# A change to a kernel

A Trainium2 kernel in Tile for eight cores. Each change is traced through the code before it is run; then its result is given, and at the end why.

## The inputs

From the reference program:

~~~python
D_MODEL = 1024
BATCH = 1
SEQ = 256
DEPTH = 1
HEAD_DIM = 64
ROPE_THETA = 10000.0
NORM_EPS = 1e-6
NEG = -1e30
NSA_HEADS = 12
NSA_KV_GROUPS = 3
NSA_HPG = NSA_HEADS // NSA_KV_GROUPS
CMP_BLOCK = 32
CMP_STRIDE = 16
CMP_HIDDEN = 256
SLC_BLOCK = 64
SLC_TOPK = 16
WIN_SIZE = 512
SLC_Q_BLOCK = 64
WIN_Q_BLOCK = 128
DIL_PAIRS = ((128, 1), (512, 4), (2048, 16))
DIL_GROUPS = len(DIL_PAIRS)
DIL_HPG = 4
DIL_HEADS = DIL_GROUPS * DIL_HPG
DIL_NKEYS = max(w // d + 1 for w, d in DIL_PAIRS)
DIL_Q_BLOCK = 128
D_FF = 4 * D_MODEL
Q_A_COLS = NSA_HEADS * HEAD_DIM
KV_A_COLS = NSA_KV_GROUPS * HEAD_DIM
GATE_A_COLS = 3 * NSA_HEADS
QKV_B_COLS = DIL_HEADS * HEAD_DIM
IN_SIZES = (Q_A_COLS, KV_A_COLS, KV_A_COLS, KV_A_COLS, KV_A_COLS, KV_A_COLS, KV_A_COLS,
            GATE_A_COLS, QKV_B_COLS, QKV_B_COLS, QKV_B_COLS, D_MODEL, D_MODEL)
IN_COLS = sum(IN_SIZES)
SPLIT_POINTS = tuple(int(c) for c in np.cumsum(IN_SIZES)[:-1])
_drawn_inputs = setup_float32
def setup_float32(seed: int = 0) -> dict:
    key = jax.random.key(0)
    ks = jax.random.split(key, 21)
    L = DEPTH
    def nrm(k, shape, scale):
        return scale * jax.random.normal(k, shape, jnp.float32)
    def gain(k, n):
        return 1.0 + 0.02 * jax.random.normal(k, (L, n), jnp.float32)
    return {
        "x": jax.random.normal(ks[0], (BATCH, SEQ, D_MODEL), jnp.float32),
        "norm1_g": gain(ks[1], D_MODEL),
        "w_in": nrm(ks[2], (L, D_MODEL, IN_COLS), D_MODEL ** -0.5),
        "q_norm_a": gain(ks[3], HEAD_DIM),
        "k_norm_cmp": gain(ks[4], HEAD_DIM),
        "k_norm_slc": gain(ks[5], HEAD_DIM),
        "k_norm_win": gain(ks[6], HEAD_DIM),
        "cmp_k_pos": nrm(ks[7], (L, CMP_BLOCK, HEAD_DIM), 0.2),
        "cmp_k_w1": nrm(ks[8], (L, CMP_BLOCK * HEAD_DIM, CMP_HIDDEN), (CMP_BLOCK * HEAD_DIM) ** -0.5),
        "cmp_k_w2": nrm(ks[9], (L, CMP_HIDDEN, HEAD_DIM), CMP_HIDDEN ** -0.5),
        "cmp_v_pos": nrm(ks[10], (L, CMP_BLOCK, HEAD_DIM), 0.2),
        "cmp_v_w1": nrm(ks[11], (L, CMP_BLOCK * HEAD_DIM, CMP_HIDDEN), (CMP_BLOCK * HEAD_DIM) ** -0.5),
        "cmp_v_w2": nrm(ks[12], (L, CMP_HIDDEN, HEAD_DIM), CMP_HIDDEN ** -0.5),
        "q_norm_b": gain(ks[13], HEAD_DIM),
        "k_norm_b": gain(ks[14], HEAD_DIM),
        "w_o_a": nrm(ks[15], (L, Q_A_COLS, D_MODEL), Q_A_COLS ** -0.5),
        "w_o_b": nrm(ks[16], (L, DIL_HPG * HEAD_DIM, D_MODEL), (DIL_HPG * HEAD_DIM) ** -0.5),
        "w_out": nrm(ks[17], (L, D_MODEL, D_MODEL), D_MODEL ** -0.5),
        "norm2_g": gain(ks[18], D_MODEL),
        "w_up": nrm(ks[19], (L, D_MODEL, D_FF), D_MODEL ** -0.5),
        "w_down": nrm(ks[20], (L, D_FF, D_MODEL), D_FF ** -0.5),
    }
def setup_float32(seed=0):
    import zlib
    import numpy as np
    out = dict(_drawn_inputs(seed))
    spreads = {}
    factors = {'norm1_g': 8.0,
     'q_norm_a': 8.0,
     'k_norm_cmp': 21.825,
     'k_norm_slc': 8.0,
     'k_norm_win': 8.0,
     'cmp_k_pos': 4.916,
     'q_norm_b': 8.0,
     'k_norm_b': 8.0,
     'norm2_g': 9.471,
     'cmp_v_pos': 6.636}
    for name, (base, spread) in spreads.items():
        noise = np.random.default_rng([zlib.crc32(name.encode()), seed]).standard_normal(out[name].shape)
        drawn = base * np.exp(spread * noise) if base else spread * noise
        out[name] = __import__('jax').numpy.asarray(drawn.astype(out[name].dtype))
    for name, factor in factors.items():
        out[name] = (out[name] * factor).astype(out[name].dtype)
    return out
def setup_inputs():
    return {k: jnp.asarray(v).astype(jnp.bfloat16) for k, v in setup_float32(0).items()}
~~~

## The kernel

This version passes the check below. Parts that the changes do not touch are left out, as marked.

~~~python
import numpy as np
import ml_dtypes
import concourse.bass as bass
from concourse import mybir
BF = mybir.dt.bfloat16
F16 = mybir.dt.float16
F32 = mybir.dt.float32
ALU = mybir.AluOpType
ACTF = mybir.ActivationFunctionType
AX = mybir.AxisListType
EPS = 1e-6
NEG = -1e30
# ... lines 13 to 24 left out
T_E = 1024
T_CM = T_E + 128
# ... lines 27 to 29 left out
def _tables():
    bf = ml_dtypes.bfloat16
    half = 32
    inv = 10000.0 ** (-np.arange(half, dtype=np.float64) / half)
    tok = np.arange(128)[:, None] + 128 * np.arange(2)[None, :]
    ang = tok[:, :, None] * inv
    cos, sin = np.cos(ang), np.sin(ang)
    t16 = np.zeros((128, 128 + 256), np.float16)
    t16[:, 0:128] = np.eye(128)
    cs = np.stack([np.concatenate([cos, cos], -1), np.concatenate([-sin, sin], -1)], 1)
    t16[:, 128:] = cs.reshape(128, 256)
    idb = np.eye(128).astype(bf)
    cend = 16 * np.arange(15) + 31
    angc = np.tile(cend, 3)[:, None] * inv
    tc32 = np.zeros((45, 132), np.float32)
    tc32[:, 0:64] = 8 * np.concatenate([np.cos(angc), np.cos(angc)], -1)
# ... lines 46 to 52 stand in the diff
        qt = 128 * (t // 16) + 16 * c + t % 16
        d = qt[:, None] - keys[None, :]
        masks = [d >= 0, (d >= 0) & (d <= 128), (d >= 0) & (d % 4 == 0), (d >= 0) & (d % 16 == 0)]
        for i, m in enumerate(masks):
# ... lines 57 to 65 stand in the diff
        gb[qt < 31, :, 0] = NEG
        t32[c, :, T_GB:T_GB + 9] = gb.reshape(32, 9)
    return t16, idb, tc32, t32.astype(bf), sel.astype(bf)
def kernel(tc, ins, outs):
    nc = tc.nc
    x = ins["x"][0]
    out = outs[0][0]
    w_in = ins["w_in"][0].rearrange("(k p) c -> p k c", p=128)
    t16_np, idb_np, tc32_np, t32_np, sel_np = _tables()
    t16_d = nc.inline_tensor(t16_np, name="t16_d")
    idb_d = nc.inline_tensor(idb_np, name="idb_d")
    tc32_d = nc.inline_tensor(tc32_np, name="tc32_d")
# ... lines 78 to 80 left out
    with tc.sbuf_pool(name="sb", bufs=1) as sb, tc.psum_pool(name="ps", bufs=1) as pp:
        def st(shape, dt, name):
            return sb.tile(shape, dt, name=name, tag=name)
        def pw(shape, dt, name):
            return pp.tile(shape, dt, name=name, tag="w", bufs=4)
        def pt(shape, dt, name):
            return pp.tile(shape, dt, name=name, tag="t", bufs=2)
        def pg(shape, dt, name):
            return pp.tile(shape, dt, name=name, tag="g", bufs=1)
        def pc(shape, dt, name):
            return pp.tile(shape, dt, name=name, tag="c", bufs=1)
        idb = st([128, 128], BF, "idb")
        x_sb = st([128, 2, 1024], BF, "x_sb")
        wv = st([128, 8, 256], BF, "wv")
        wk = st([128, 8, 256], BF, "wk")
        wq = st([128, 8, 256], BF, "wq")
        w1 = st([64, 2, 32, 32], BF, "w1")
# ... lines 98 to 107 stand in the diff
        wg = st([128, 8, 36], BF, "wg")
        wga = st([128, 8, 256], BF, "wga")
# ... lines 110 to 112 left out
        wout = st([128, 8, 128], BF, "wout")
        wup = st([128, 8, 512], BF, "wup")
        wdn = st([128, 4, 1024], BF, "wdn")
        vall = st([128, 8, 390], F16, "vall")
        kall = st([128, 8, 3, 128], F16, "kall")
        qz = st([128, 2, 8, 96], F16, "qz")
        gall = st([64, 8, 45], F16, "gall")
        yall = [st([128, 8, 128], BF, f"yall{i}") for i in range(2)]
# ... lines 121 to 127 stand in the diff
        zb = st([128, 512], BF, "zb")
        epsb = st([128, 1], F32, "epsb")
        eps64 = st([128, 1], F32, "eps64")
        vs = st([128, 3, 2, 65], F16, "vs")
        vall5 = vall[:].rearrange("p r (i b d) -> p r i b d", i=3, b=2)
# ... lines 133 to 139 stand in the diff
        nc.vector.memset(zb[:], 0.0)
# ... lines 141 to 155 stand in the diff
                v = base_lo + e * 192 + (pid // 4) * (base_hi - base_lo)
                v = v + (pid // 5 + pid // 6 + pid // 7) * (step_hi - 192)
                if fix7:
                    v = v - (pid // 7) * fix7
# ... lines 160 to 170 stand in the diff
            nc.vector.memset(vs[:, :, :, 64:65], 1.0)
            nc.vector.memset(w2b[:], 0.0)
            def warm(n):
                wps = pw([128, 512], F32, "wps")
                for _ in range(n):
                    nc.tensor.matmul(wps[:], zb[:, 0:128], zb[:], start=True, stop=True)
            def hold(ap):
# ... lines 178 to 183 stand in the diff
            xTs = []
            for b in range(2):
                xT = pt([128, 8, 128], BF, "xT")
                for k in range(8):
                    nc.tensor.transpose(xT[:, k, :], x_sb[:, b, 128 * k:128 * k + 128], idb[:])
                xTs.append(xT)
                if b == 0:
# ... lines 191 to 211 stand in the diff
                for k in range(8):
                    nc.tensor.matmul(psc[:, 128 * b:128 * b + 128], wkc[:, k, :], hT[:, k, 128 * b:128 * b + 128], start=k == 0, stop=k == 7)
            def proj(ps, w, b):
                for k in range(8):
                    nc.tensor.matmul(ps[b][:], hT[:, k, 128 * b:128 * b + 128], w[:, k, 0:192], start=k == 0, stop=k == 7)
            def project(w, name):
                ps = [pw([128, 192], F32, f"{name}{b}") for b in range(2)]
                for b in range(2):
# ... lines 220 to 225 stand in the diff
                nc.tensor.matmul(rbp[:, b, :], ones[:], dgr[:, b, :], start=True, stop=True)
            proj_c(0)
            proj_c(1)
            cosT = t16[:, 128:256].rearrange("p (b d) -> p b d", b=2)
            sinT = t16[:, 256:384].rearrange("p (b d) -> p b d", b=2)
            id16 = t16[:, 0:128]
            Ct = st([128, 2, 2, 64], F16, "Ct")
            Stt = st([128, 2, 2, 64], F16, "Stt")
            def tables(j):
                nc.gpsimd.tensor_tensor(Ct[:, j], cosT, gsb[:, j:j + 1, :].broadcast_to([128, 2, 64]), ALU.mult)
                nc.gpsimd.tensor_tensor(Stt[:, j, :, 0:32], sinT[:, :, 0:32], gsb[:, j:j + 1, 32:64].broadcast_to([128, 2, 32]), ALU.mult)
                nc.gpsimd.tensor_tensor(Stt[:, j, :, 32:64], sinT[:, :, 32:64], gsb[:, j:j + 1, 0:32].broadcast_to([128, 2, 32]), ALU.mult)
            tables(1)
            tables(0)
            class Heads:
                def __init__(self, ps, nm):
# ... lines 242 to 248 stand in the diff
                    nc.scalar.activation(self.raw[:, b], self.ps[b][:].rearrange("p (i d) -> p i d", i=3), ACTF.Copy, scale=rr[:, b:b + 1])
                def squares(self, b):
# ... lines 251 to 258 stand in the diff
                    raw = self.raw
                    nc.vector.tensor_tensor(ta[:], raw[:, b], Ct[:, j, b:b + 1, :].broadcast_to([128, 3, 64]), ALU.mult)
                    nc.vector.tensor_tensor(tb[:, :, 0:32], raw[:, b, :, 32:64], Stt[:, j, b:b + 1, 0:32].broadcast_to([128, 3, 32]), ALU.mult)
                    nc.vector.tensor_tensor(tb[:, :, 32:64], raw[:, b, :, 0:32], Stt[:, j, b:b + 1, 32:64].broadcast_to([128, 3, 32]), ALU.mult)
                    self.t[b] = (ta, tb)
                def join(self, b):
                    ta, tb = self.t[b]
# ... lines 266 to 275 stand in the diff
            K.squares(1)
            K.norms()
            K.rotate(1, 0)
            K.rotate(1, 1)
# ... lines 280 to 290 stand in the diff
            for b in range(2):
                nc.gpsimd.tensor_tensor(
                    hTo[:, :, b, :], hT[:].rearrange("p k (b t) -> p k b t", b=2)[:, :, b, bass.ds(pidg * 16, 16)],
                    rbo[:, b:b + 1, :].broadcast_to([128, 8, 16]), ALU.mult)
            K.join(1)
            kn = st([128, 3, 2, 64], F16, "kn")
            for b in range(2):
                K.scale(kn, b)
            psq = project(wq, "psq")
            kTp = pt([128, 3, 128], F16, "kTp")
# ... lines 301 to 303 left out
            kT = st([128, 3, 128], F16, "kT")
            Q = Heads(psq, "q")
            Q.evac(0)
            Q.squares(0)
            Q.evac(1)
# ... lines 309 to 319 stand in the diff
                Q.scale(qn, b)
            for b in range(2):
                nc.scalar.activation(vs[:, :, b, 0:64], psv[b][:].rearrange("p (i d) -> p i d", i=3), ACTF.Copy, scale=rr[:, b:b + 1])
            E32 = t32[:, T_E:T_E + 128]
# ... lines 324 to 330 stand in the diff
                    for e in range(2):
                        nc.tensor.transpose(qTp[64 * e:64 * e + 64, i, b, :], qn[:, i, b, :], id16)
            qT = st([128, 8, 3, 2, 16], F16, "qT")
            for i in range(3):
                eng = nc.vector.tensor_copy if i != 1 else nc.scalar.copy
                eng(qT[:, :, i].rearrange("p s b t -> p b s t"), qTp[:, i].rearrange("p b (s t) -> p b s t", s=8))
            for hf in range(2):
                cc.remote_dma_broadcast_einops(
                    qz[64 * hf:64 * hf + 64, hf], qT[64 * hf:64 * hf + 64].rearrange("p s i b t -> p (s i b t)"),
                    remote_sem=sq, rearrange="R p (S f) -> S p R f")
            cc.remote_dma_broadcast_einops(vall[:], vs[:].rearrange("p i b d -> p (i b d)"), remote_sem=sv, repeat="R p f -> S p R f")
# ... lines 342 to 349 stand in the diff
            hps = pc([64, 4, 15], F32, "hps")
            for t in range(32):
                for kv in (1, 0):
# ... lines 353 to 358 stand in the diff
            z = st([64, 45], F32, "z")
            nc.scalar.activation(z[:], hf2[:, 0:45], ACTF.Identity, bias=hb[:])
# ... lines 361 to 363 left out
            nc.vector.tensor_tensor(z2[:], zc[:], zc[:], ALU.mult)
            nc.vector.tensor_scalar(z2[:], z2[:], 0.044715, 1.0, ALU.mult, ALU.add)
            nc.vector.tensor_tensor(z2[:], z2[:], zc[:], ALU.mult)
            thz = st([64, 45], F32, "thz")
            nc.scalar.activation(thz[:], z2[:], ACTF.Exp, scale=-2 * 0.7978845608028654)
            nc.scalar.activation(thz[:], thz[:], ACTF.Ln, bias=1.0)
            nc.scalar.activation(thz[:], thz[:], ACTF.Exp, scale=-1.0)
            ge = st([64, 45], F16, "ge")
            nc.vector.tensor_tensor(ge[:], z[:], thz[:], ALU.mult)
            cc.remote_dma_broadcast_einops(gall[:], ge[:], remote_sem=sg, repeat="R p f -> S p R f")
            hold(wga[0:1, 0, 128:129])
            nc.sync.dma_start(out=wga[:, :, 128:256], in_=w_in[:, :, bass.ds(5284 + pid * 128, 128)])
            nc.sync.dma_start(out=wga[:, :, 0:128], in_=w_in[:, :, bass.ds(4260 + pid * 128, 128)])
            woa = ins["w_o_a"][0]
# ... lines 378 to 381 left out
                )
# ... lines 383 to 388 stand in the diff
            nc.gpsimd.tensor_tensor(Sc[:, 0:32], tcc[:, 64:96], kncb[:, 32:64], ALU.mult)
            nc.gpsimd.tensor_tensor(Sc[:, 32:64], tcc[:, 96:128], kncb[:, 0:32], ALU.mult)
            P = st([128, 9, 256], BF, "P")
            PT = st([128, 9, 2, 128], BF, "PT")
            nm = st([128, 9], F32, "nm")
            nmp = st([128, 2], F32, "nmp")
            qf = qz[:].rearrange("p b r f -> p b (r f)")
            cc.wait_inc(sk, 16, acquire=[kall[:]])
            cc.wait_inc(sq, 32, acquire=[qz[:]])
            SD = []
            for half in range(2):
                n = 2 - half
                S = pw([128, n, 256], F32, "SD")
                nc.tensor.matmul(S[:], E32, t32[:, 256 + 512 * half:256 + 512 * half + 256 * n].rearrange("p (n k) -> p n k", n=n),
# ... lines 403 to 412 left out
            def score(g):
                S = pw([128, 2, 256], F32, "S")
                nc.tensor.matmul(S[:], E32, t32[:, 0:256].unsqueeze(1).broadcast_to([32, 2, 256]), start=True, stop=False, skip_group_check=True)
                for b in range(2):
                    for kd in range(2):
                        nc.tensor.matmul(S[:, kd, 128 * b:128 * b + 128], qf[:, b, 128 * g:128 * g + 128], kall[:, 4 + kd, g, :],
                                         start=False, stop=b == 1 and kd == 1, skip_group_check=True)
                SN.append(S)
            def top(g):
                nc.vector.tensor_reduce(nm[:, 2 * g:2 * g + 2], SN[g][:], AX.X, ALU.max, negate=True)
            def expo(g, kd):
                u = 2 * g + kd
                nc.scalar.activation(P[:, u, :], SN[g][:, kd, :], ACTF.Exp, bias=nm[:, u:u + 1])
            def turn(u0, n):
                pT = pt([128, n, 2, 128], BF, "pT")
                for u in range(n):
                    for b in range(2):
                        nc.tensor.transpose(pT[:, u, b, :], P[:, u0 + u, 128 * b:128 * b + 128], idb[:])
                return pT
            def unturn(eng, u0, n, pT):
                eng(PT[:, u0:u0 + n], pT[:])
            def values(g):
                O = pw([128, 2, 65], F32, "O")
                for kd in range(2):
                    for b in range(2):
                        nc.tensor.matmul(O[:, kd, :], PT[:, 2 * g + kd, b, :], vall5[:, 4 + kd, g, b, :],
                                         start=kd == 0 and b == 0, stop=b == 1, skip_group_check=True)
                return O
            def weights(g, O):
                nc.vector.scalar_tensor_tensor(cf[:, g, :], thn3[:, g, 1:3], 1.0, O[:, :, 64], ALU.add, ALU.mult)
                nc.vector.reciprocal(cf[:, g, :], cf[:, g, :])
# ... lines 444 to 462 stand in the diff
            rdd = st([128, 1], F32, "rdd")
            ssc = st([45, 1], F32, "ssc")
            rsc = st([45, 1], F32, "rsc")
            kcr = st([45, 128], F32, "kcr")
            ka = st([45, 64], F32, "ka")
            kb = st([45, 64], F32, "kb")
            kcn = st([45, 64], F16, "kcn")
            vcb = st([45, 3, 64], BF, "vcb")
            kcTs = st([64, 45], F16, "kcTs")
# ... lines 472 to 474 left out
            cfc = st([128, 3], F32, "cfc")
# ... lines 476 to 480 left out
            gz = st([128, 2, 256], F32, "gz")
            tha = st([128, 2, 256], F32, "tha")
            score(0)
            score(1)
            for half in range(2):
                nc.vector.tensor_reduce(nmp[:, half:half + 1], SD[half][:].rearrange("p n k -> p (n k)"), AX.X, ALU.max, negate=True)
            nc.vector.tensor_tensor(nm[:, 6:7], nmp[:, 0:1], nmp[:, 1:2], ALU.min)
            for half in range(2):
# ... lines 489 to 508 stand in the diff
                for k in range(8):
                    nc.tensor.matmul(
                        gns[32 * h:32 * h + 32, :].rearrange("p (g j) -> p g j", g=3),
# ... lines 512 to 538 stand in the diff
            Od = pw([128, 65], F32, "Od")
            for h in range(4):
                for gp in range(3):
                    for b in range(2):
# ... lines 543 to 569 stand in the diff
            combine(1, O1)
            pcT = pt([45, 128], BF, "pcT")
            nc.tensor.transpose(pcT[:], Pc[:].rearrange("p g c -> p (g c)"), idb[:])
            nc.scalar.copy(PcT[:], pcT[:])
            weights(2, O2)
            combine(2, O2)
# ... lines 576 to 581 stand in the diff
                nc.tensor.transpose(yTp[:], y[:, 2 * pr:2 * pr + 2].rearrange("p i d -> p (i d)"), idb[:])
                if pr == 0:
                    nc.scalar.copy(yT[:, pr], yTp[:])
                else:
                    nc.vector.tensor_copy(yT[:, pr], yTp[:])
# ... lines 587 to 602 stand in the diff
            xTo = st([128, 256], F32, "xTo")
            g2f = st([128, 1], F32, "g2f")
            xTg = st([128, 256], F32, "xTg")
            nc.scalar.copy(xTo[:], xoT[:])
            nc.scalar.copy(g2f[:], g2[:])
            nc.scalar.activation(xTg[:], xTo[:], ACTF.Copy, scale=g2f[:])
            warm(2)
# ... lines 610 to 616 left out
            cc.wait_inc(sy[0], 16, acquire=[yall[0][:]])
# ... lines 618 to 620 left out
            cc.wait_inc(sy[1], 16, acquire=[yall[1][:]])
            for b in range(2):
# ... lines 623 to 631 left out
                cc.remote_dma_broadcast_einops(mall[b][:], mT[:, b], remote_sem=sm[b], repeat="R p f -> S p R f")
# ... lines 633 to 635 left out
            for b in range(2):
                bt = slice(128 * b, 128 * b + 128)
                cc.wait_inc(sm[b], 16, acquire=[mall[b][:]])
# ... lines 639 to 641 left out
                nc.vector.scalar_tensor_tensor(x2g[:, b], psX[:], g2f[:], xTg[:, bt], ALU.mult, ALU.add)
                cc.remote_dma_broadcast_einops(h2all[b][:], x2g[:, b], remote_sem=sh[b], repeat="R p f -> S p R f")
                nc.vector.tensor_tensor(x2s[:, b], psX[:], xTo[:, bt], ALU.add)
            for b in range(2):
                cc.remote_dma_broadcast_einops(x2o[b][:], x2s[:, b], remote_sem=sx[b], rearrange="R p (S f) -> S p R f")
            hold(wdn[0:1, 0, 0:1])
            nc.sync.dma_start(out=wdn[:], in_=wdnv)
            bsp = pc([128, 128], F32, "bsp")
            E2 = t32[:, T_E2:T_E2 + 128]
            nc.tensor.matmul(bsp[:], E2, E2, start=True, stop=True)
            bs = st([128, 128], F32, "bs")
            nc.scalar.copy(bs[:], bsp[:])
            warm(4)
# ... lines 655 to 661 stand in the diff
                    cc.wait_inc(sx[b], 16, acquire=[x2o[b][:]])
                    nc.tensor.transpose(x2t[:, b, :], x2o[b][:].rearrange("p n t -> p (n t)"), idb[:])
                nc.vector.tensor_copy(x2k[:], x2t[:])
                for b in range(2):
                    nc.scalar.activation(junk[:, 0:128], x2k[:, b], ACTF.Square, accum_out=ss2[:, b:b + 1])
            def residual_end():
                sp2 = pc([128, 2], F32, "sp2")
                nc.tensor.matmul(sp2[:], bs[:], ss2[:], start=True, stop=True)
                nc.vector.tensor_scalar(r2[:], sp2[:], 1.0 / 1024, EPS, ALU.mult, ALU.add)
                nc.vector.reciprocal(r2[:], r2[:])
            uT = st([128, 4, 256], BF, "uT")
            for b in range(2):
                bt = slice(128 * b, 128 * b + 128)
                cc.wait_inc(sh[b], 16, acquire=[h2all[b][:]])
                for mp in range(2):
                    psU = pw([128, 2, 128], F32, "psU")
                    for mm in range(2):
                        m = 2 * mp + mm
                        for k in range(8):
                            nc.tensor.matmul(psU[:, mm, :], wup[:, k, 128 * m:128 * m + 128], h2all[b][:, k, :], start=k == 0, stop=k == 7)
# ... lines 682 to 710 stand in the diff
~~~

## The check

Each version is built for the chip and then run in the instruction-level simulator with its race detector on. The run must end, and the outputs must be finite and agree with the reference within bounds. A version can fail by a data race, a semaphore race, a deadlock, NaN or inf, wrong values, a read of memory that it has not written, or a refusal by the build. The simulator fills memory that was never written with NaN and refuses most reads of bytes that still belong to an earlier tile. Tile gives a tile its slot at its first write; tiles of one tag take their slots in the order in which the code first writes them, while other ready work may be reordered; a deadlock over slots is found when the kernel is built.

## Change 1, to the kernel above

~~~diff
--- before.py
+++ after.py
@@ -46,7 +46,7 @@
     tc32[:, 64:128] = 8 * np.concatenate([-np.sin(angc), np.sin(angc)], -1)
     tc32[:, 128:131] = 1.0 * (np.arange(45)[:, None] // 15 == np.arange(3)[None, :])
     t32 = np.zeros((8, 32, T_W), np.float32)
-    sel = np.zeros((8, 5, 256), np.float32)
+    sel = np.zeros((8, 3, 256), np.float32)
     keys = np.arange(256)
     for c in range(8):
         t = np.arange(32)
@@ -57,9 +57,9 @@
             t32[c, :, 256 * i:256 * i + 256] = np.where(m, 0.0, NEG)
         t32[c, :, T_E:T_E + 128] = np.tile(np.eye(32), (1, 4))
         t32[c, 0:16, T_E2:T_E2 + 128] = np.tile(np.eye(16), (1, 8))
-        sel[c, 0 if c < 4 else 1, 0:128] = 1.0
-        kt = 4 if c < 4 else (2 if c == 4 else 3)
-        sel[c, kt, 128:256] = 8.0
+        sel[c, 0 if c < 4 else 1, 0:128] = 0.125
+        kt = 2 if c < 4 else (0 if c == 4 else 1)
+        sel[c, kt, 128:256] = 1.0
         cm = np.where(cend[None, :] <= qt[:, None], 0.0, NEG)
         t32[c, :, T_CM:T_CM + 45] = np.tile(cm, (1, 3))
         gb = np.zeros((32, 3, 3), np.float32)
@@ -98,10 +98,10 @@
         wkc = st([128, 8, 64], BF, "wkc")
         t16 = st([128, 384], F16, "t16")
         t32 = st([32, T_W], BF, "t32")
-        selt = st([5, 256], BF, "selt")
+        selt = st([3, 256], BF, "selt")
         tcc = st([45, 132], F32, "tcc")
         g1r = st([8, 128], BF, "g1r")
-        gains = st([5, 64], BF, "gains")
+        gains = [st([2, 64], BF, "gainq"), st([3, 64], BF, "gaink")]
         kncb = st([45, 64], BF, "kncb")
         pos = st([32, 2, 64], BF, "pos")
         w2b = st([64, 8, 128], BF, "w2b")
@@ -121,7 +121,7 @@
         mall = [st([128, 8, 128], BF, f"mall{i}") for i in range(2)]
         h2all = [st([128, 8, 128], BF, f"h2all{i}") for i in range(2)]
         x2o = [st([128, 8, 16], BF, f"x2o{i}") for i in range(2)]
-        rs = [st([128, 8, 128], BF, f"rs{i}") for i in range(2)]
+        rs = [st([128, 8, w], BF, f"rs{i}") for i, w in enumerate((128, 64, 64))]
         gath = [st([128, 8, 128], BF, f"gath{i}") for i in range(2)]
         kcall = st([64, 8, 256], F16, "kcall")
         ones = st([128, 128], F16, "ones")
@@ -133,7 +133,7 @@
         cmgr = tc.collective(
             replica_groups=[list(range(8))],
             shared_outs=[kcall[:], vall[:], kall[:], qz[:], gall[:]] + [t[:] for l in (yall, mall, h2all, x2o, rs, gath) for t in l],
-            sems=17,
+            sems=19,
         )
         order = tc.manual_schedule(engines={ET.PE, ET.Activation, ET.DVE, ET.Pool, ET.SP})
         order.__enter__()
@@ -141,15 +141,16 @@
         nc.vector.memset(qz[:], 0.0)
         nc.scalar.dma_start(out=x_sb[:, 0], in_=x[0:128, :])
         nc.scalar.dma_start(out=idb[:], in_=idb_d[:, :])
+        nc.scalar.dma_start(out=x_sb[:, 1], in_=x[128:256, :])
         nc.scalar.dma_start(out=g1r[:], in_=ins["norm1_g"][0].rearrange("(k p) -> k p", p=128))
-        nc.scalar.dma_start(out=x_sb[:, 1], in_=x[128:256, :])
         nc.scalar.preload_act_table_set("natural_log_exp_and_others")
-        for i, n in enumerate(["q_norm_a", "q_norm_b", "k_norm_slc", "k_norm_win", "k_norm_b"]):
-            nc.gpsimd.dma_start(out=gains[i:i + 1, :], in_=ins[n][:, :])
+        for j, i, n in ((1, 0, "k_norm_slc"), (1, 1, "k_norm_win"), (1, 2, "k_norm_b"), (0, 0, "q_norm_a"), (0, 1, "q_norm_b")):
+            nc.gpsimd.dma_start(out=gains[j][i:i + 1, :], in_=ins[n][:, :])
         pid = nc.sync.partition_id()
         with cmgr as cc:
             sc_, sv, sk, sq, sg, *rest = cc.sems
-            sy, sm, sh, sx, sr, sf = (rest[2 * i:2 * i + 2] for i in range(6))
+            sy, sm, sh, sx = (rest[2 * i:2 * i + 2] for i in range(4))
+            sr, sf = rest[8:11], rest[11:14]
             pidg = nc.gpsimd.partition_id()
             def win(base_lo, base_hi, step_hi, fix7):
                 e = pid % 4
@@ -160,11 +161,17 @@
                 return nc.s_assert_within(v, 0, 6052, skip_runtime_bounds_check_because="the index is in range(8)")
             nc.sync.dma_start(out=selt[:], in_=sel_d[bass.ds(pid, 1), :, :].rearrange("o t c -> (o t) c"))
             nc.sync.dma_start(out=wk[:], in_=w_in[:, :, bass.ds(win(2724, 1152, 384, 0), 256)])
+            nc.sync.dma_start(out=t16[:], in_=t16_d[:, :])
             nc.sync.dma_start(out=wkc[:], in_=w_in[:, :, bass.ds(768 + 64 * pid - 64 * (pid // 4), 64)])
-            nc.sync.dma_start(out=t16[:], in_=t16_d[:, :])
             nc.sync.dma_start(out=wq[:], in_=w_in[:, :, bass.ds(win(0, 1956, 192, 0), 256)])
             nc.sync.dma_start(out=t32[:], in_=t32_d[bass.ds(pid, 1), :, :].rearrange("o t c -> (o t) c"))
+            nc.sync.dma_start(out=kncb[:], in_=ins["k_norm_cmp"][0:1, :].broadcast_to([45, 64]))
+            nc.sync.dma_start(out=tcc[:], in_=tc32_d[:, :])
             nc.sync.dma_start(out=wv[:], in_=w_in[:, :, bass.ds(win(3492, 1344, 384, 0), 256)])
+            nc.sync.dma_start(out=pos[:, 0, :], in_=ins["cmp_k_pos"][0])
+            nc.sync.dma_start(out=pos[:, 1, :], in_=ins["cmp_v_pos"][0])
+            for kv, n in ((1, "cmp_v_w1"), (0, "cmp_k_w1")):
+                nc.sync.dma_start(out=w1[:, kv], in_=ins[n][0].rearrange("(t d) h -> d t h", d=64))
             nc.vector.memset(epsb[:], EPS)
             nc.vector.memset(eps64[:], 64 * EPS)
             nc.vector.memset(ones[:], 1.0)
@@ -178,6 +185,11 @@
                 nc.gpsimd.memset(ap, 0.0)
             warm(6)
             g1T = st([128, 8], F32, "g1T")
+            gsb = st([128, 2, 64], F32, "gsb")
+            def gains_of(j):
+                gps = pc([128, 64], F32, "gps")
+                nc.tensor.matmul(gps[:], selt[0:2 + j, 128 * j:128 * j + 128], gains[j][:], start=True, stop=True)
+                return gps
             hT = st([128, 8, 256], F16, "hT")
             ssx = st([128, 2], F32, "ssx")
             junk = st([128, 1024], BF, "junk")
@@ -191,21 +203,18 @@
                     g1ps = pc([128, 8], BF, "g1ps")
                     nc.tensor.transpose(g1ps[:], g1r[:], idb[0:8, 0:8])
                     nc.vector.tensor_copy(g1T[:], g1ps[:])
+                gpk = gains_of(1)
                 nc.scalar.activation(junk[:], x_sb[:, b, :], ACTF.Square, accum_out=ssx[:, b:b + 1])
+                if b == 0:
+                    nc.scalar.copy(gsb[:, 1], gpk[:])
                 for hh in range(2):
                     nc.vector.tensor_tensor(hT[:, 4 * hh:4 * hh + 4, 128 * b:128 * b + 128], xT[:, 4 * hh:4 * hh + 4],
                                             g1T[:, 4 * hh:4 * hh + 4].unsqueeze(2).broadcast_to([128, 4, 128]), ALU.mult)
             rr = st([128, 2], F32, "rr")
+            rb = st([128, 256], F32, "rb")
             dgr = st([128, 2, 128], F16, "dgr")
-            gsb = st([128, 2, 64], F32, "gsb")
-            gps = pc([128, 2, 64], F32, "gps")
-            for j in range(2):
-                nc.tensor.matmul(gps[:, j, :], selt[:, 128 * j:128 * j + 128], gains[:], start=True, stop=True)
             nc.scalar.activation(rr[:], ssx[:], ACTF.Ln, scale=1.0 / 1024, bias=epsb[:])
             nc.scalar.activation(rr[:], rr[:], ACTF.Exp, scale=-0.5)
-            nc.scalar.copy(gsb[:], gps[:])
-            for b in range(2):
-                nc.scalar.activation(dgr[:, b, :], idb[:], ACTF.Copy, scale=rr[:, b:b + 1])
             psc = pw([64, 256], F32, "psc")
             psk = [pw([128, 192], F32, f"psk{b}") for b in range(2)]
             def proj_c(b):
@@ -220,6 +229,7 @@
                     proj(ps, w, b)
                 return ps
             proj(psk, wk, 0)
+            gpq = gains_of(0)
             proj(psk, wk, 1)
             rbp = pg([128, 2, 128], F32, "rbp")
             for b in range(2):
@@ -242,7 +252,8 @@
                     self.ps, self.nm = ps, nm
                     self.raw = st([128, 2, 3, 64], F16, f"raw{nm}")
                     self.ssq = st([128, 2, 3], F32, f"ssq{nm}")
-                    self.rsd = st([128, 2, 3], F32, f"rsd{nm}")
+                    self.lns = st([128, 2, 3], F32, f"lns{nm}")
+                    self.rsd = st([128, 2, 3], F16, f"rsd{nm}")
                     self.sqr = st([128, 3, 64], F16, f"sqr{nm}")
                     self.t = [None, None]
                 def evac(self, b):
@@ -251,8 +262,8 @@
                     for i in range(3):
                         nc.scalar.activation(junk[:, 64 * i:64 * i + 64], self.raw[:, b, i, :], ACTF.Square, accum_out=self.ssq[:, b, i:i + 1])
                 def norms(self):
-                    nc.scalar.activation(self.rsd[:], self.ssq[:], ACTF.Ln, bias=eps64[:])
-                    nc.scalar.activation(self.rsd[:], self.rsd[:], ACTF.Exp, scale=-0.5)
+                    nc.scalar.activation(self.lns[:], self.ssq[:], ACTF.Ln, scale=1.0 / 64, bias=epsb[:])
+                    nc.scalar.activation(self.rsd[:], self.lns[:], ACTF.Exp, scale=-0.5)
                 def rotate(self, j, b):
                     ta = st([128, 3, 64], F16, f"ta{self.nm}{b}")
                     tb = st([128, 3, 64], F16, f"tb{self.nm}{b}")
@@ -266,10 +277,12 @@
                     nc.vector.tensor_tensor(ta[:], ta[:], tb[:], ALU.add)
                 def scale(self, out, b):
                     nc.vector.tensor_tensor(out[:, :, b, :], self.t[b][0][:], self.rsd[:, b, :].unsqueeze(2).broadcast_to([128, 3, 64]), ALU.mult)
-            rb = st([128, 256], F32, "rb")
             kcs = st([64, 256], F16, "kcs")
             K = Heads(psk, "k")
             K.evac(0)
+            nc.scalar.copy(gsb[:, 0], gpq[:])
+            for b in range(2):
+                nc.scalar.activation(dgr[:, b, :], idb[:], ACTF.Copy, scale=rr[:, b:b + 1])
             K.squares(0)
             K.evac(1)
             nc.scalar.copy(rb[:], rbp[:].rearrange("p b t -> p (b t)"))
@@ -280,11 +293,6 @@
             K.join(0)
             nc.vector.tensor_tensor(kcs[:], psc[:], rb[0:64, :], ALU.mult)
             cc.remote_dma_broadcast_einops(kcall[:], kcs[:], remote_sem=sc_, repeat="R p f -> S p R f")
-            hold(pos[0:1, 0, 0:1])
-            nc.sync.dma_start(out=pos[:, 0, :], in_=ins["cmp_k_pos"][0])
-            nc.sync.dma_start(out=pos[:, 1, :], in_=ins["cmp_v_pos"][0])
-            for kv, n in ((1, "cmp_v_w1"), (0, "cmp_k_w1")):
-                nc.sync.dma_start(out=w1[:, kv], in_=ins[n][0].rearrange("(t d) h -> d t h", d=64))
             hTo = st([128, 8, 2, 16], F16, "hTo")
             rbo = st([128, 2, 16], F32, "rbo")
             nc.gpsimd.tensor_copy(rbo[:], rb[:].rearrange("p (b t) -> p b t", b=2)[:, :, bass.ds(pidg * 16, 16)])
@@ -309,11 +317,11 @@
             Q.rotate(0, 0)
             nc.vector.tensor_copy(kT[:], kTp[:])
             cc.remote_dma_broadcast_einops(kall[:], kT[:], remote_sem=sk, repeat="R p i k -> S p R i k")
-            nc.vector.tensor_tensor(Q.sqr[:], Q.raw[:, 1], Q.raw[:, 1], ALU.mult)
+            nc.gpsimd.tensor_tensor(Q.sqr[:], Q.raw[:, 1], Q.raw[:, 1], ALU.mult)
+            Q.rotate(0, 1)
             Q.join(0)
             nc.vector.tensor_reduce(Q.ssq[:, 1, :], Q.sqr[:], AX.X, ALU.add)
             Q.norms()
-            Q.rotate(0, 1)
             Q.join(1)
             qn = st([128, 3, 2, 64], F16, "qn")
             for b in range(2):
@@ -324,7 +332,6 @@
             pop = pc([64, 2, 32], BF, "pop")
             for kv in range(2):
                 nc.tensor.transpose(pop[:, kv], pos[:, kv], idb[0:32, 0:32])
-            warm(2)
             qTp = pt([128, 3, 2, 128], F16, "qTp")
             for b in range(2):
                 for i in range(3):
@@ -342,8 +349,6 @@
             hold(w2b[0:1, 0, 0:1])
             nc.sync.dma_start(out=w2b[0:32, :, 0:64], in_=ins["cmp_k_w2"][0].rearrange("(r h) d -> h r d", h=32))
             nc.sync.dma_start(out=w2b[32:64, :, 64:128], in_=ins["cmp_v_w2"][0].rearrange("(r h) d -> h r d", h=32))
-            nc.sync.dma_start(out=kncb[:], in_=ins["k_norm_cmp"][0:1, :].broadcast_to([45, 64]))
-            nc.sync.dma_start(out=tcc[:], in_=tc32_d[:, :])
             nc.sync.dma_start(out=wg[:], in_=w_in[:, :, 1920:1956])
             cc.wait_inc(sc_, 16, acquire=[kcall[:]])
             nc.scalar.copy(kcall[:].rearrange("p (kv s) t -> p kv s t", kv=2)[:, :, 3, 0:32], pop[:])
@@ -353,6 +358,7 @@
                     nc.tensor.matmul(
                         hps[32 * kv:32 * kv + 32], w1[:, kv, t, :],
                         kcall[:, 4 * kv:4 * kv + 4, t:t + 225:16], start=t == 0, stop=t == 31, skip_group_check=True)
+            warm(3)
             hf2 = hps[:].rearrange("p g c -> p (g c)")
             hb = st([64, 1], F32, "hb")
             nc.scalar.copy(hb[:], hf2[:, 45:46])
@@ -383,6 +389,7 @@
             nc.sync.dma_start(out=wo[64:128, 1], in_=ins["w_o_b"][0].rearrange("(h d) c -> d h c", d=64))
             nc.sync.dma_start(out=xo[:], in_=x.rearrange("(b p) d -> p b d", p=128)[:, :, bass.ds(pid * 128, 128)])
             nc.sync.dma_start(out=g2[:], in_=ins["norm2_g"].rearrange("o p -> p o"))
+            nc.sync.dma_start(out=wout[:], in_=ins["w_out"][0].rearrange("(k p) c -> p k c", p=128))
             Cc = st([45, 64], F32, "Cc")
             Sc = st([45, 64], F32, "Sc")
             nc.gpsimd.tensor_tensor(Cc[:], tcc[:, 0:64], kncb[:], ALU.mult)
@@ -444,19 +451,6 @@
             def combine(g, O):
                 nc.scalar.activation(owa[:, g, :], O[:, 0, 0:64], ACTF.Copy, scale=cf[:, g, 0:1])
                 nc.vector.scalar_tensor_tensor(ow[:, g, :], O[:, 1, 0:64], cf[:, g, 1:2], owa[:, g, :], ALU.mult, ALU.add)
-            def gate_psum(m):
-                gtp = pg([128, 256], F32, "gtp")
-                for k in range(8):
-                    nc.tensor.matmul(gtp[:], wga[:, k, 128 * m:128 * m + 128], hT[:, k, :], start=k == 0, stop=k == 7)
-                nc.vector.tensor_tensor(gz[:, m], gtp[:], rb[:], ALU.mult)
-                nc.gpsimd.tensor_single_scalar(gz[:, m], gz[:, m], -40.0, ALU.max)
-            def gate_step(m, i):
-                if i == 0:
-                    nc.scalar.activation(tha[:, m], gz[:, m], ACTF.Exp, scale=-1.0)
-                elif i == 1:
-                    nc.scalar.activation(tha[:, m], tha[:, m], ACTF.Ln, bias=1.0)
-                else:
-                    nc.scalar.activation(tha[:, m], tha[:, m], ACTF.Exp, scale=-1.0)
             thn = st([128, 9], F32, "thn")
             thn3 = thn[:].rearrange("p (g j) -> p g j", g=3)
             y = st([128, 4, 64], BF, "y")
@@ -489,20 +483,30 @@
                 n = 2 - half
                 nc.scalar.activation(P[:, 6 + 2 * half:6 + 2 * half + n, :], SD[half][:], ACTF.Exp, bias=nm[:, 6:7])
             top(0)
-            top(1)
-            score(2)
-            expo(0, 0)
-            expo(0, 1)
-            td0 = turn(6, 2)
-            td1 = turn(8, 1)
-            top(2)
-            unturn(nc.vector.tensor_copy, 6, 2, td0)
-            unturn(nc.vector.tensor_copy, 8, 1, td1)
-            t0 = turn(0, 2)
             cc.wait_inc(sg, 16, acquire=[gall[:]])
             cps = pc([45, 128], F32, "cps")
             for R in range(8):
                 nc.tensor.matmul(cps[:], gall[:, R, :], w2b[:, R, :], start=R == 0, stop=R == 7)
+            score(2)
+            td0 = turn(6, 2)
+            td1 = turn(8, 1)
+            top(1)
+            nc.scalar.copy(kcr[:], cps[:])
+            expo(0, 0)
+            nc.scalar.activation(junk[0:45, 0:64], kcr[:, 0:64], ACTF.Square, accum_out=ssc[:])
+            expo(0, 1)
+            nc.scalar.activation(rsc[:], ssc[:], ACTF.Ln, bias=eps64[0:45, :])
+            nc.scalar.activation(rsc[:], rsc[:], ACTF.Exp, scale=-0.5)
+            nc.gpsimd.tensor_tensor(vcb[:], kcr[:, 64:128].unsqueeze(1).broadcast_to([45, 3, 64]),
+                                    tcc[:, 128:131].unsqueeze(2).broadcast_to([45, 3, 64]), ALU.mult)
+            unturn(nc.vector.tensor_copy, 6, 2, td0)
+            nc.vector.tensor_tensor(ka[:], kcr[:, 0:64], Cc[:], ALU.mult)
+            nc.vector.tensor_tensor(kb[:, 0:32], kcr[:, 32:64], Sc[:, 0:32], ALU.mult)
+            nc.vector.tensor_tensor(kb[:, 32:64], kcr[:, 0:32], Sc[:, 32:64], ALU.mult)
+            unturn(nc.vector.tensor_copy, 8, 1, td1)
+            nc.vector.tensor_tensor(ka[:], ka[:], kb[:], ALU.add)
+            top(2)
+            nc.vector.tensor_scalar(kcn[:], ka[:], rsc[:], None, ALU.mult)
             gns = pg([128, 9], F32, "gns")
             nc.tensor.matmul(gns[:], E32, t32[:, T_GB:T_GB + 9], start=True, stop=False, skip_group_check=True)
             for h in range(4):
@@ -512,27 +516,21 @@
                         hTo[:, k].rearrange("p b t -> p (b t)"),
                         wg[:, k, :].rearrange("p (g h j) -> p g h j", g=3, h=4)[:, :, h, :],
                         start=False, stop=k == 7, skip_group_check=True)
-            unturn(nc.vector.tensor_copy, 0, 2, t0)
+            t0 = turn(0, 2)
             expo(1, 0)
-            nc.scalar.copy(kcr[:], cps[:])
-            nc.scalar.activation(junk[0:45, 0:64], kcr[:, 0:64], ACTF.Square, accum_out=ssc[:])
-            expo(1, 1)
-            nc.scalar.activation(rsc[:], ssc[:], ACTF.Ln, bias=eps64[0:45, :])
-            nc.scalar.activation(rsc[:], rsc[:], ACTF.Exp, scale=-0.5)
-            nc.vector.tensor_tensor(ka[:], kcr[:, 0:64], Cc[:], ALU.mult)
-            nc.vector.tensor_tensor(kb[:, 0:32], kcr[:, 32:64], Sc[:, 0:32], ALU.mult)
-            nc.vector.tensor_tensor(kb[:, 32:64], kcr[:, 0:32], Sc[:, 32:64], ALU.mult)
-            nc.vector.tensor_single_scalar(thn[:], gns[:], -85.0, ALU.max)
-            nc.vector.tensor_tensor(ka[:], ka[:], kb[:], ALU.add)
-            nc.vector.tensor_scalar(kcn[:], ka[:], rsc[:], None, ALU.mult)
-            nc.gpsimd.tensor_tensor(vcb[:], kcr[:, 64:128].unsqueeze(1).broadcast_to([45, 3, 64]),
-                                    tcc[:, 128:131].unsqueeze(2).broadcast_to([45, 3, 64]), ALU.mult)
-            expo(2, 0)
-            t1 = turn(2, 2)
-            unturn(nc.vector.tensor_copy, 2, 2, t1)
             kcTp = pc([64, 45], F16, "kcTp")
             nc.tensor.transpose(kcTp[:], kcn[:], id16[0:45, 0:45])
+            expo(1, 1)
             nc.scalar.copy(kcTs[:], kcTp[:])
+            Sp = pc([128, 45], F32, "Sp")
+            nc.tensor.matmul(Sp[:], E32, t32[:, T_CM:T_CM + 45], start=True, stop=False, skip_group_check=True)
+            for g in range(3):
+                nc.tensor.matmul(Sp[:, 15 * g:15 * g + 15], qf[0:64, 0, 128 * g:128 * g + 128], kcTs[:, 15 * g:15 * g + 15],
+                                 start=False, stop=g == 2, skip_group_check=True)
+            Sp3 = Sp[:].rearrange("p (g c) -> p g c", g=3)
+            expo(2, 0)
+            nc.vector.tensor_single_scalar(thn[:], gns[:], -85.0, ALU.max)
+            unturn(nc.vector.tensor_copy, 0, 2, t0)
             expo(2, 1)
             nc.scalar.activation(thn[:], thn[:], ACTF.Exp, scale=-1.0)
             cc.wait_inc(sv, 16, acquire=[vall[:]])
@@ -543,27 +541,22 @@
                         hd = 4 * gp + h
                         nc.tensor.matmul(Od[32 * h:32 * h + 32, :], PT[:, 6 + gp, b, 32 * h:32 * h + 32], vall5[:, hd // 3, hd % 3, b, :],
                                          start=gp == 0 and b == 0, stop=gp == 2 and b == 1)
-            Sp = pc([128, 45], F32, "Sp")
-            nc.tensor.matmul(Sp[:], E32, t32[:, T_CM:T_CM + 45], start=True, stop=False, skip_group_check=True)
-            for g in range(3):
-                nc.tensor.matmul(Sp[:, 15 * g:15 * g + 15], qf[0:64, 0, 128 * g:128 * g + 128], kcTs[:, 15 * g:15 * g + 15],
-                                 start=False, stop=g == 2, skip_group_check=True)
-            Sp3 = Sp[:].rearrange("p (g c) -> p g c", g=3)
+            t1 = turn(2, 2)
             O0 = values(0)
-            t2 = turn(4, 2)
             nc.vector.tensor_reduce(nmc[:], Sp3, AX.X, ALU.max, negate=True)
             nc.vector.reciprocal(rdd[:], Od[:, 64:65])
             nc.vector.tensor_tensor(sc[:], Sp3, nmc[:].unsqueeze(2).broadcast_to([128, 3, 15]), ALU.add)
             nc.scalar.activation(sc[:], sc[:], ACTF.Exp)
+            unturn(nc.vector.tensor_copy, 2, 2, t1)
             nc.scalar.activation(y[:, 3], Od[:, 0:64], ACTF.Copy, scale=rdd[:])
+            t2 = turn(4, 2)
             O1 = values(1)
-            gate_psum(1)
-            unturn(nc.vector.tensor_copy, 4, 2, t2)
             nc.vector.tensor_reduce(dnc[:], sc[:], AX.X, ALU.add)
             weights(0, O0)
             nc.vector.scalar_tensor_tensor(cfc[:], thn3[:, :, 0], 1.0, dnc[:], ALU.add, ALU.mult)
+            unturn(nc.vector.tensor_copy, 4, 2, t2)
+            nc.vector.reciprocal(cfc[:], cfc[:])
             weights(1, O1)
-            nc.vector.reciprocal(cfc[:], cfc[:])
             nc.vector.tensor_tensor(Pc[:], sc[:], cfc[:].unsqueeze(2).broadcast_to([128, 3, 15]), ALU.mult)
             O2 = values(2)
             combine(0, O0)
@@ -576,6 +569,10 @@
             Oc = pc([128, 3, 64], F32, "Oc")
             nc.tensor.matmul(Oc[:], PcT[:], vcb[:], start=True, stop=True)
             nc.vector.tensor_tensor(y[:, 0:3], Oc[:], ow[:], ALU.add)
+            gtp = pg([128, 2, 256], F32, "gtp")
+            def gate_psum(m):
+                for k in range(8):
+                    nc.tensor.matmul(gtp[:, m], wga[:, k, 128 * m:128 * m + 128], hT[:, k, :], start=k == 0, stop=k == 7)
             yT = st([128, 2, 128], BF, "yT")
             def send_y(pr):
                 yTp = pt([128, 128], BF, "yTp")
@@ -587,16 +584,17 @@
                 cc.remote_dma_broadcast_einops(yall[pr][:], yT[:, pr], remote_sem=sy[pr], repeat="R p f -> S p R f")
             send_y(0)
             send_y(1)
-            hold(wout[0:1, 0, 0:1])
-            nc.sync.dma_start(out=wout[:], in_=ins["w_out"][0].rearrange("(k p) c -> p k c", p=128))
+            gate_psum(1)
+            gate_psum(0)
+            hold(wup[0:1, 0, 0:1])
             wupv = ins["w_up"][0].rearrange("(k p) c -> p k c", p=128)
             wdnv = ins["w_down"][0].rearrange("(k p) c -> p k c", p=128)
             nc.sync.dma_start(out=wup[:, 0:4], in_=wupv[:, 0:4])
-            for i in range(3):
-                gate_step(1, i)
-            gate_psum(0)
-            for i in range(3):
-                gate_step(0, i)
+            nc.vector.tensor_tensor(gz[:], gtp[:], rb[:].unsqueeze(1).broadcast_to([128, 2, 256]), ALU.mult)
+            nc.vector.tensor_single_scalar(gz[:], gz[:], -40.0, ALU.max)
+            nc.scalar.activation(tha[:], gz[:], ACTF.Exp, scale=-1.0)
+            nc.scalar.activation(tha[:], tha[:], ACTF.Ln, bias=1.0)
+            nc.scalar.activation(tha[:], tha[:], ACTF.Exp, scale=-1.0)
             xoT = pt([128, 256], BF, "xoT")
             for b in range(2):
                 nc.tensor.transpose(xoT[:, 128 * b:128 * b + 128], xo[:, b, :], idb[:])
@@ -655,7 +653,6 @@
             x2k = st([128, 2, 128], F32, "x2k")
             r2 = st([128, 2], F32, "r2")
             ss2 = st([128, 2], F32, "ss2")
-            fin = st([128, 2, 128], BF, "fin")
             def residual():
                 x2t = pt([128, 2, 128], BF, "x2t")
                 for b in range(2):
@@ -682,29 +679,42 @@
                     rl = sb.tile([128, 2, 128], F32, name="rl", tag="rl", bufs=2)
                     nc.scalar.activation(rl[:], psU[:], ACTF.Relu)
                     nc.vector.tensor_tensor(uT[:, 2 * mp:2 * mp + 2, bt], psU[:], rl[:], ALU.mult)
-            def down(b):
-                part = st([128, 1024], BF, f"part{b}")
-                for n in range(2):
-                    psD = pw([128, 512], F32, "psD")
+            parts = ((0, 0, 128), (1, 0, 64), (1, 64, 64))
+            def down(i):
+                b, c0, w = parts[i]
+                part = st([128, 8, w], BF, f"part{i}")
+                for n in range(0, 8, 512 // w):
+                    nn = 512 // w
+                    psD = pw([128, nn, w], F32, "psD")
                     for m in range(4):
-                        nc.tensor.matmul(psD[:], uT[:, m, 128 * b:128 * b + 128], wdn[:, m, 512 * n:512 * n + 512], start=m == 0, stop=m == 3)
-                    nc.vector.tensor_copy(part[:, 512 * n:512 * n + 256], psD[:, 0:256])
-                    nc.scalar.copy(part[:, 512 * n + 256:512 * n + 512], psD[:, 256:512])
-                cc.remote_dma_broadcast_einops(rs[b][:], part[:], remote_sem=sr[b], rearrange="R (S t) (n c) -> S (n t) R c", sizes={"S": 8, "n": 8})
-            def finish(b):
-                cc.wait_inc(sr[b], 16, acquire=[rs[b][:]])
-                psF = pw([128, 128], F32, "psF")
+                        nc.tensor.matmul(psD[:], uT[:, m, 128 * b:128 * b + 128],
+                                         wdn[:, m, :].rearrange("p (n c) -> p n c", c=128)[:, n:n + nn, c0:c0 + w], start=m == 0, stop=m == 3)
+                    h = nn // 2
+                    nc.vector.tensor_copy(part[:, n:n + h], psD[:, 0:h])
+                    nc.scalar.copy(part[:, n + h:n + nn], psD[:, h:nn])
+                cc.remote_dma_broadcast_einops(rs[i][:], part[:].rearrange("p n c -> p (n c)"), remote_sem=sr[i],
+                                               rearrange="R (S t) (n c) -> S (n t) R c", sizes={"S": 8, "n": 8})
+            def finish(i):
+                b, c0, w = parts[i]
+                cc.wait_inc(sr[i], 16, acquire=[rs[i][:]])
+                psF = pw([128, w], F32, "psF")
                 for R in range(8):
-                    nc.tensor.matmul(psF[:], idb[:], rs[b][:, R, :], start=R == 0, stop=R == 7)
-                nc.vector.scalar_tensor_tensor(fin[:, b], psF[:], r2[:, b:b + 1], x2k[:, b], ALU.mult, ALU.add)
-                cc.remote_dma_broadcast_einops(gath[b][:], fin[:, b], remote_sem=sf[b], repeat="R (n t) c -> S (R t) n c", sizes={"n": 8})
+                    nc.tensor.matmul(psF[:], idb[:], rs[i][:, R, :], start=R == 0, stop=R == 7)
+                fin = st([128, w], BF, f"fin{i}")
+                nc.vector.scalar_tensor_tensor(fin[:], psF[:], r2[:, b:b + 1], x2k[:, b, c0:c0 + w], ALU.mult, ALU.add)
+                cc.remote_dma_broadcast_einops(gath[b][:, :, c0:c0 + w], fin[:], remote_sem=sf[i],
+                                               repeat="R (n t) c -> S (R t) n c", sizes={"n": 8})
+            down(0)
             residual()
-            down(0)
+            down(1)
             residual_end()
-            down(1)
+            down(2)
             finish(0)
             finish(1)
-            for b in range(2):
-                cc.wait_inc(sf[b], 16, acquire=[gath[b][:]])
-                (nc.sync if b == 0 else nc.scalar).dma_start(out=out[128 * b:128 * b + 128, :], in_=gath[b][:].rearrange("p n c -> p (n c)"))
+            finish(2)
+            cc.wait_inc(sf[0], 16, acquire=[gath[0][:]])
+            nc.sync.dma_start(out=out[0:128, :], in_=gath[0][:].rearrange("p n c -> p (n c)"))
+            for i in (1, 2):
+                cc.wait_inc(sf[i], 16, acquire=[gath[1][:, :, parts[i][1]:parts[i][1] + 64]])
+            nc.scalar.dma_start(out=out[128:256, :], in_=gath[1][:].rearrange("p n c -> p (n c)"))
         order.__exit__(None, None, None)
~~~

### Trace

1. The hunks, in diff order.
 - `sel` goes from 5 rows to 3, with new row numbers and scales; `selt` becomes [3,256]; `gains` splits into [2,64] and [3,64].
 - `rs` gets three tiles of width 128, 64, 64; `sems` goes 17 to 19; some ACT-queue and SP-queue loads are reordered or moved earlier, and `hold(pos...)` goes.
 - `gains_of` in tag "c" replaces one `gps` tile; `gsb` is written in two halves; the `rb` tile call moves up; the `dgr` activations move down to after `K.evac(0)`.
 - `norms` gets a new scale, tile `lns`, and F16 `rsd`; one Q square moves to Pool; `warm` calls change.
 - The `wout` load moves earlier; attention steps are reordered; both gates share one `gtp` in tag "g"; `hold` now guards `wup`.
 - `down`/`finish` run three parts, with per-part `fin`, `sr[i]` and `sf[i]`.

2. Gains arithmetic. The old `kt` picked row 4 (k_norm_b) for c<4, row 2 (slc) for c=4, otherwise row 3 (win). The new list puts slc, win, b in rows 0, 1, 2 of `gains[1]`, and `kt = 2 if c < 4 else (0 if c == 4 else 1)` picks the same gains. `selt[0:2 + j, ...]` contracts 2 rows for j=0 and 3 for j=1, matching both tiles. The old rsd was (ssq+64eps)^-0.5; the new one is (ssq/64+eps)^-0.5, eight times larger. The factors 0.125 and 1.0 replace 1.0 and 8.0, so the products agree.

3. Semaphores. `sc_, sv, sk, sq, sg` take 5, which leaves 14: `rest[0:8]` in four pairs, then `rest[8:11]` and `rest[11:14]`. The total of 19 matches `sems=19`.

4. First loop. `gpk = gains_of(1)` stands at the indentation of the `for b` body, so it runs for b=0 and b=1. For b=0 it takes the "c" bank once `g1ps` has been copied by `nc.vector.tensor_copy(g1T[:], g1ps[:])`, and `nc.scalar.copy(gsb[:, 1], gpk[:])` reads it. For b=1 the second `gps` waits for that copy and has no reader. It is wasted work; ACT's copy depends on no later PE instruction, so no cycle forms.

5. The moved `dgr` write. Who writes `dgr` before its first read? The old `for b ... nc.scalar.activation(dgr[:, b, :], idb[:], ...)` stood before `psc = pw(...)`, and that copy is removed. The printed order is now: `rr` Ln and Exp; `proj(psk, wk, 0)`; `gpq = gains_of(0)`; `proj(psk, wk, 1)`; then `nc.tensor.matmul(rbp[:, b, :], ones[:], dgr[:, b, :], start=True, stop=True)` for b=0 and 1. That is top-level code, not a helper body called later. Next come `proj_c`, `tables(1)`, `tables(0)`, the class, `K = Heads(psk, "k")`, `K.evac(0)`, and only then the two `dgr` activations.

6. Does anything order that matmul after the activations? Tile builds RAW, WAR and WAW edges from the access history as instructions are traced. At the matmul the history of `dgr` is empty, so no RAW edge arises. When the activation is traced, the earlier read gives a WAR edge: ACT waits for PE, the reverse of what is needed. The manual schedule names PE and Activation; nothing printed adds an edge the other way. The matmul therefore reads a [128,128] F16 tile per b that no instruction has written, and which has not even received its slot. This holds on every schedule.

7. Same question for `gsb`. `tables(0)` on Pool reads `gsb[:, 0:1, :]` and `gsb[:, 0:1, 32:64]`. The only earlier write is `gsb[:, 1]`; `nc.scalar.copy(gsb[:, 0], gpq[:])` comes after `K.evac(0)`, later in the code. `tables(0)` runs before the class is defined. Its half of `gsb` is unwritten at that point: a second certain read of unwritten memory. `tables(1)` is covered by the copy for b=0.

8. Consequences. `rb` is copied from `rbp`, so NaN would reach `kcs`, `hTo` and the gates if execution went on; `Ct[:, 0]` would spoil Q. A cycle is not formed: ACT's `dgr` waits on a PE matmul that itself waits on nothing ACT issues later. The early `rb = st(...)` call is harmless, since a slot is taken at the first write.

9. Moved loads. `pos`, `w1`, `kncb`, `tcc` and `wout` are each in a tile of their own tag, with readers later in the code; losing a `hold` memset only lets them start sooner. `hold(wup...)` is followed by the `wup[:, 0:4]` load, ordered by overlap.

10. Attention slots. Tag "w" runs SD0, SD1, S0, S1, S2, Od, O0, O1, O2: `score(2)` reuses SD0 after its Exp, Od reuses SD1, O0 waits for `expo(0,1)`, O2 for `expo(2,1)`. All these readers come earlier in ACT and DVE order. Tag "t" runs td0, td1, t0, t1, t2, and each reuse follows the matching `unturn`. In tag "c", cps, kcTp and Sp each follow the previous tile's copy. No slot cycle appears.

11. `gtp` is 2×256×4 = 2048 bytes, one bank. `gate_psum(1)` finishes before `gate_psum(0)` starts; the Trainium skill's PSUM page says the first matmul of a group clears the written-bits of the bank, not the data, so the finished half survives.

12. Tail. w=128 gives nn=4 with n=0 and 4; w=64 gives nn=8 with n=0 only; `psD` is 512 fp32 either way, one bank. `parts` covers columns 0:128, 0:64, 64:128, and both `sf[1]` and `sf[2]` are waited for before the second output load of `gath[1]`. Sizes agree with `rs`.

13. Weighing. The bookkeeping, slots and tail hold. Two reads precede their only writers in the code: `dgr` in the `rbp` matmul and `gsb[:, 0]` in `tables(0)`. Both are certain. The forecast is a read of never-written memory, reported either when the simulator meets it or as a tile read before its first write; a build refusal or a NaN report is the lesser possibility.

Verdict before the run: it reads memory that it has not written, or goes out of bounds (chance of passing: 5 in 100).

### Result

The version read memory that it had not written, or went out of bounds.

~~~text
concourse.bass_interp.WorkerFailure: Worker process crashed during simulation: 1 (exit code 1), 2 (exit code 1), 3 (exit code 1), 4 (exit code 1), 5 (exit code 1), 6 (exit code 1), 7 (exit code 1), 8 (exit code 1)
Worker 1 raised RuntimeError: Attempt to read data for sbuf tensor dgr_233 (id: 61) accessed memory that's uninitialized
(The other workers' errors are in this exception's `raised`, and on stderr.)
~~~

## Trying a fix

Steps 5 and 6 found this fault: worker 1's `dgr_233` is the `dgr` tile that the `rbp` matmul reads. Step 7's `gsb[:, 0]` in `tables(0)` is the same slip. Moving both readers below the writers keeps the change's ACT order, with `K.evac(0)` first.

~~~diff
--- before.py
+++ after.py
@@ -233,6 +233,4 @@
             proj(psk, wk, 1)
             rbp = pg([128, 2, 128], F32, "rbp")
-            for b in range(2):
-                nc.tensor.matmul(rbp[:, b, :], ones[:], dgr[:, b, :], start=True, stop=True)
             proj_c(0)
             proj_c(1)
@@ -247,5 +245,4 @@
                 nc.gpsimd.tensor_tensor(Stt[:, j, :, 32:64], sinT[:, :, 32:64], gsb[:, j:j + 1, 0:32].broadcast_to([128, 2, 32]), ALU.mult)
             tables(1)
-            tables(0)
             class Heads:
                 def __init__(self, ps, nm):
@@ -284,4 +281,6 @@
             for b in range(2):
                 nc.scalar.activation(dgr[:, b, :], idb[:], ACTF.Copy, scale=rr[:, b:b + 1])
+                nc.tensor.matmul(rbp[:, b, :], ones[:], dgr[:, b, :], start=True, stop=True)
+            tables(0)
             K.squares(0)
             K.evac(1)
~~~

Each `rbp` matmul now follows its `dgr` activation, and `tables(0)` follows the copy into `gsb[:, 0]`, so both reads gain a dependency. `K.evac(0)` needs only the finished `psk[0]`, so PE and ACT form no cycle; `rb` is still copied later. The slots and the semaphore total stay as they were. The remaining risk is a fault later in the attention or the three-part tail, which the early stop hid, or the F16 `rsd` rounding. Chance of passing: 85 in 100.

The patched version passed the check.

The run confirms that with both readers below their writers the check passes; nothing was run on a chip. The patch cures the fault. It gives up the PE order in which the `rbp` matmuls preceded `proj_c`. No run tested the `tables(0)` move alone. The forecast's "needs only the finished `psk[0]`" is false: `K.evac(0)` also reads `rr`, written earlier on ACT. The unread second `gps` of `gains_of(1)` could go too.

## Why change 1 failed

The rule, from the code and the message: for most reads, a tile, or the part of it that is read, must be written by an instruction traced before its first reader. Before the change, the `dgr` activations and `nc.scalar.copy(gsb[:], gps[:])` stood ahead of the projections, so each reader got its wait.

A chip would be harmed as well (not run): nothing in the program puts the matmul behind the `dgr` writes, and it would multiply whatever bytes lay in that SBUF, so `rb`, which scales `kcs` and the gates, would be computed from those bytes.

The trace in hindsight. The forecast of the trace was right, by the right cause. Steps 5 and 6 decided it. Step 7's second fault is real in the code but not named by the message; the patched version has neither, and no run tested that second one alone.

Step 10 holds where it concerns tag "c": `kcTp` waits for the copy of `cps` into `kcr`, and `Sp` waits for the copy of `kcTp` into `kcTs`. Step 4 holds on the second `gps` of `gains_of(1)`: the copy is under `if b == 0`. Step 12 miscalls the last DMA a load: `nc.scalar.dma_start(out=out[128:256, :], ...)` stores `gath[1]` to the output.

The doubt of step 13, whether the build would refuse first, is settled: the simulator reported it. Step 9 on the moved loads rests partly on left-out lines; the patched version keeps those moves and passed.

To carry over. When a change moves a producer later in a Tile kernel, check that every reader of its tile, or of its half of a tile, still stands after it in traced order, since a read traced first gets no wait on a later write.
